# A change to a kernel

A Trainium2 kernel in raw Bass. Each change is traced through the code before it is run; then its result is given, and at the end why.

## The inputs

From the reference program:

~~~python
D_MODEL = 2048
BATCH = 1
SEQ = 256
DEPTH = 1
GRID_W = 64
CTX_LEN = 256
GLA_HEADS = 8
GLA_DK = 64
GLA_DV = 128
GLA_RANK = 16
GLA_TAU = 16.0
GLA_CHUNK = 64
DIFF_HEADS = 8
DIFF_DQK = 64
DIFF_DV = 128
D_FF = 5632
CONV_W = 3
Q_BLOCK = 128
ROPE_THETA = 10000.0
EPS = 1e-6
GLA_QK = GLA_HEADS * GLA_DK
GLA_V = GLA_HEADS * GLA_DV
DIFF_QK = DIFF_HEADS * 2 * DIFF_DQK
DIFF_V = DIFF_HEADS * DIFF_DV
IN_SIZES = [GLA_QK, GLA_QK, GLA_V, GLA_V, GLA_RANK, GLA_RANK, DIFF_QK, DIFF_QK, DIFF_V]
D_IN = sum(IN_SIZES)
IN_OFFSETS = [int(v) for v in np.cumsum(IN_SIZES)[:-1]]
MEM_LEN = 256
NEG_BIG = 1e9
MLA_HEADS = 8
MLA_NOPE = 128
MLA_ROPE = 64
MLA_V = 128
MLA_Q_RANK = 512
MLA_KV_RANK = 512
NSA_HEADS = 4
NSA_DK = 192
NSA_DV = 128
CMP_LEN = 32
CMP_STRIDE = 16
SLC_LEN = 64
SLC_TOPN = 16
WIN = 512
MEM_HEADS = 4
MEM_DH = 128
MLA_WIDTH = MLA_HEADS * MLA_V
NSA_WIDTH = NSA_HEADS * NSA_DV
MEM_WIDTH = MEM_HEADS * MEM_DH
MIX_WIDTH = MLA_WIDTH + NSA_WIDTH + MEM_WIDTH
def setup_inputs(seed=0):
    out = dict(first_inputs(seed))
    for name, value in second_inputs(seed + 1).items():
        if name != "x":
            out[name + "_2"] = value
    return out
def setup_inputs(seed=0):
    import zlib
    import numpy as np
    out = dict(_drawn_inputs(seed))
    spreads = {}
    factors = {'b_ada': 3.055,
     'norm1_w': 4.773,
     'b_a_f': 3.277,
     'b_a_b': 3.605,
     'gla_onorm_w': 8.0,
     'diff_qnorm_w': 8.0,
     'diff_knorm_w': 8.0,
     'lambda_q1': 6.512,
     'lambda_k1': 8.0,
     'lambda_q2': 6.924,
     'lambda_k2': 8.0,
     'diff_onorm_w': 8.0,
     'b_gate': 8.0,
     'norm2_w': 3.852,
     'conv_b': 8.0,
     'norm_g_2': 8.0,
     'q_norm_g_2': 8.0,
     'kv_norm_g_2': 8.0,
     'cmp_pe_k_2': 22.737,
     'cmp_pe_v_2': 64.0,
     'cmp_w1k_2': 5.479,
     'cmp_w2k_2': 5.324,
     'mem_norm_g_2': 8.0,
     'final_norm_g_2': 31.215}
    for name, (base, spread) in spreads.items():
        noise = np.random.default_rng([zlib.crc32(name.encode()), seed]).standard_normal(out[name].shape)
        drawn = base * np.exp(spread * noise) if base else spread * noise
        out[name] = __import__('jax').numpy.asarray(drawn.astype(out[name].dtype))
    for name, factor in factors.items():
        out[name] = (out[name] * factor).astype(out[name].dtype)
    return out
~~~

## The kernel

This version passes the check below. Parts that the changes do not touch are left out, as marked.

~~~python
import math
from contextlib import ExitStack
import numpy as np
import concourse.bass as bass
from concourse import mybir
F32 = mybir.dt.float32
ACT = mybir.ActivationFunctionType
ALU = mybir.AluOpType
AXX = mybir.AxisListType.X
P = 128
T = 256
D = 2048
KD = D // P
# ... lines 14 to 16 left out
GC = 16
# ... lines 18 to 30 left out
VROW, _at = {}, 0
for _n, _c in VECTORS:
    VROW[_n] = _at
    _at += _c
for _a, _b in HALF_ROWS:
    VROW[_a] = _at
    _at += 1
# ... lines 38 to 50 stand in the diff
        a, n = CCOL[name]
        c[:, a:a + n] = np.asarray(value, np.float32).reshape(P, n)
    p = np.arange(P)
    put("ident", np.eye(P))
    put("ones", np.ones((P, P)))
# ... lines 56 to 78 left out
    rel = tok[None, None, :] - q[:, :, None]
# ... lines 80 to 84 left out
    put("cmprel", np.where(ok, crel, MASKED))
    put("cmpmask", ok)
    blk = p[:, None, None] // 16 == np.arange(8)[None, :, None]
    io = np.arange(16)[None, None, :]
# ... lines 89 to 97 stand in the diff
    return [(w, r * kp, min(kt, n - r), kp, col, width, step) for r in range(0, n, kt)]
def phases():
# ... lines 100 to 116 stand in the diff
    phase("up", KF // 4, [(panel("w_up", 0, step=512), (0,)), (panel("w_up", DFF, step=512), (1,))])
    phase("down", 2, [(panel("w_down", 0, rows=DFF, step=1024), (0,)), (panel("w_down", 512, rows=DFF, step=1024), (1,))])
    phase("mem", 1, [(panel("w_mem_kv_2", 0), (0,)), (panel("w_mem_kv_2", 512), (1,))])
    jobs = [(panel("w_in_2", c, w, kt=min(16, SLOT_WORDS // w)), (n % 2,)) for n, (_, c, w) in enumerate(IN2)]
    phase("in2", 1, jobs)
# ... lines 122 to 131 left out
class Stream:
# ... lines 133 to 139 left out
        for name, (iters, jobs) in self.phases.items():
# ... lines 141 to 159 left out
    def iters(self, name):
        return self.phases[name][0]
# ... lines 162 to 170 left out
    def first(self, name, job):
# ... lines 172 to 175 left out
    def set_uses(self, name, i, job, s):
        _, _, _, _, _, uses, per_set = self.info[name]
        before = sum(s in sets for _, sets in self.phases[name][1][:job])
        return i * per_set[s] + (uses[s] + before + 1)
def build(nc, dram, out_dram, x_spill):
    st = Stream()
    ctx = ExitStack()
    with ctx:
        def sb(name, shape):
            return ctx.enter_context(nc.sbuf_tensor(name, shape, F32))
        sems = {}
        def S(name):
            if name not in sems:
                sems[name] = ctx.enter_context(nc.semaphore(name))
            return sems[name]
# ... lines 191 to 207 stand in the diff
            return psum[:, b * 512 + a:b * 512 + a + n]
        def two_banks(n):
            return psum[:, 6 * 512:8 * 512].rearrange("p (a b) -> p a b", a=2)[:, :, 0:n]
        def set_of(s):
# ... lines 212 to 217 stand in the diff
        def cut(flat, *shape):
            if len(shape) == 2:
# ... lines 220 to 223 left out
        def area(at, *shape):
            return cut(big[:, at:at + int(np.prod(shape))], *shape)
        def carea(at, *shape):
            return cut(hC[:, :, :].rearrange("p a b -> p (a b)")[:, at:at + int(np.prod(shape))], *shape)
        def larea(at, *shape):
            return cut(hL[:, :, :].rearrange("p a b -> p (a b)")[:, at:at + int(np.prod(shape))], *shape)
        vstage = area(0, 5, P)
# ... lines 231 to 236 stand in the diff
        asum = area(5120, 2, 512)
        qx = area(6144, 4, T)
        gr = area(7168, 8, T)
        dq = area(9216, 8, T)
# ... lines 241 to 248 left out
        pd = [carea(0, GC, 8, GC), carea(2048, GC, 8, GC)]
# ... lines 250 to 305 left out
        def _(sp):
            def load(name, i, c, j):
                w, row0, kt, kp, col, width, step = c
# ... lines 309 to 311 left out
                rows = dram[w][row0:row0 + kt * kp, :].rearrange("(k p) n -> p k n", p=kp)
# ... lines 313 to 325 left out
                sp.wait_ge(S("out_copied"), 4 * (t + 1))
                sp.dma_start(out_dram[0, t * P:(t + 1) * P, :], onat[:, t, :]).then_inc(S("out_stored"), 16)
# ... lines 328 to 334 stand in the diff
                done = 0
                while done < n:
# ... lines 337 to 360 left out
            for t in range(2):
                pool.dma_start(nat[:, t, :], dram["x"][0, t * P:(t + 1) * P, :]).then_inc(S(f"tokens_loaded{t}"), 16)
# ... lines 363 to 365 left out
            pool.memset(wup[:, :, :], 0.0).then_inc(S("wup_cleared"), 1)
            pool.wait_ge(S("wup_cleared"), 1)
            pool.dma_start(wup[0:16, 0, :], dram["w_a_up_f"]).then_inc(S("wup_loaded"), 16)
            pool.dma_start(wup[16:32, 1, :], dram["w_a_up_b"]).then_inc(S("wup_loaded"), 16)
# ... lines 370 to 372 left out
            pool.memset(area(KC, 5632), 0.0).then_inc(S("kc_cleared"), 1)
            pool.wait_ge(S("diff_pv_done"), 8)
# ... lines 375 to 380 stand in the diff
            pool.dma_start(w2k[0:96, :, :], dram["cmp_w2k_2"].rearrange("(h p) n -> p h n", p=96)
                           ).then_inc(S("cmp_loaded"), 16)
            pool.dma_start(w2v[:, :], dram["cmp_w2v_2"]).then_inc(S("cmp_loaded"), 16)
            pool.dma_start(pek[0:32, :], dram["cmp_pe_k_2"]).then_inc(S("cmp_loaded"), 16)
            pool.dma_start(pev[0:32, :], dram["cmp_pe_v_2"]).then_inc(S("cmp_loaded"), 16)
# ... lines 386 to 401 left out
        def _(pe):
            mm = nc.tensor.matmul
            def gemm(name, i, job, products):
                chunks, sets = st.phases[name][1][job]
                started, k0, j0 = set(), 0, st.first(name, job)
                for q, (_, _, kt, kp, _, width, _) in enumerate(chunks):
                    s = st.slot(name, j0 + q)
                    pe.wait_ge(S(f"slot_loaded{s}"), st.landed(name, i, j0 + q))
                    if q == 0:
                        for k in sets:
                            pe.wait_ge(S(f"set_read{k}"), st.set_uses(name, i, job, k))
                    slot = ring[0:kp, s, 0:kt * width].rearrange("p (k n) -> p k n", k=kt)
                    todo = [products(k0 + k, slot[:, k, :]) for k in range(kt)]
                    for m in range(len(todo[0])):
                        for k in range(kt):
                            out, b, lhsT, rhs = todo[k][m]
                            last = mm(out, lhsT, rhs, start=b not in started,
                                      stop=q == len(chunks) - 1 and k == kt - 1, skip_group_check=True)
                            started.add(b)
                    k0 += kt
                    last.then_inc(S("chunks_multiplied"), 1)
            def features(s, act, width=512, m=P):
                def products(k, w):
                    return [(set_of(s)[0:min(m, width - c), n * T:(n + 1) * T], (s, n // 2),
                             w[:, c:min(c + m, width)], act[:, k, :])
                            for n, c in enumerate(range(0, width, m))]
                return products
            def tokens(s, act, width=512):
                def products(k, w):
                    return [(set_of(s)[:, t * 512:t * 512 + width], (s, t), act[:, k, t * P:(t + 1) * P], w)
                            for t in range(2)]
# ... lines 433 to 443 left out
            for s in range(2):
                pe.sem_inc(S(f"set_read{s}"), 1)
            pe.wait_ge(S("consts_loaded"), 16)
            pe.wait_ge(S("vectors_loaded"), 16 * NVEC_DMAS)
            for n in range(5):
                rows = min(P, NVEC - n * P)
# ... lines 450 to 459 left out
            pe.wait_ge(S("vectors_copied"), 1)
# ... lines 461 to 477 stand in the diff
            gemm("gla_in", 0, 2, both(tokens(0, hL), tokens(1, hC)))
            gemm("gla_in", 0, 3, both(features(0, hL, 32), features(1, hC, 32)))
            gemm("gla_in", 0, 4, features(0, hL))
            pe.wait_ge(S("set_read0"), st.set_uses("gla_in", 0, 4, 0))
            pe.wait_ge(S("set_read1"), st.set_uses("dk_in", 0, 0, 1))
# ... lines 483 to 491 left out
            for n in range(8):
# ... lines 493 to 501 left out
                for h in range(2):
                    head = 2 * (n // 2) + h
                    for t in range(2):
                        last = mm(bank(7, 0, P)[64 * h:64 * h + 64, :], kst[:, n % 2, 1, t * P + 64 * h:t * P + 64 * h + 64],
                                  gv[:, 2 + t, head * P:(head + 1) * P], start=t == 0, stop=t == 1)
# ... lines 507 to 512 stand in the diff
                    pe.wait_ge(S("gla_normed"), p)
                else:
                    pe.wait_ge(S("states_copied"), 8)
                for h in range(2):
                    first = True
                    for d in range(2):
                        for b in BLOCKS[d]:
                            keys, tok = kc(d, b)
                            lo, hi = key_range(d, b)
                            for t in range(2):
                                if hi > t * P and lo < (t + 1) * P:
                                    last = mm(bank(4 + h, t * T + GC * b, GC),
                                              keys[64 * h:64 * h + 64, t * P - tok:(t + 1) * P - tok],
                                              qx[64 * h:64 * h + 64, 2 + d, GC * b:GC * (b + 1)],
# ... lines 527 to 538 stand in the diff
                    for t in range(2):
                        mm(bank(6 + h, 0, T), gv[:, t, head * P:(head + 1) * P], asum[:, h, t * T:(t + 1) * T],
                           start=t == 0, stop=False)
                    for d in range(2):
                        last = mm(bank(6 + h, 0, T), smem[64 * h:64 * h + 64, 2 * p + d, :],
                                  qx[64 * h:64 * h + 64, d, :], start=False, stop=d == 1)
# ... lines 545 to 560 stand in the diff
                n = 512 if g < 4 else T
                src = dq[:, 2 * g:2 * g + 2, :].rearrange("p a b -> p (a b)") if g < 4 else dk[:, g - 4, 0, :]
                mm(bank(6 + g % 2, 0, n), C("rot16"), src, start=True, stop=True).then_inc(S("qk_rotated"), 1)
# ... lines 564 to 599 left out
            for g in range(4):
# ... lines 601 to 603 left out
                mm(bank(4 + g % 2), C("ones"), dsq[:, g % 2, :], start=True, stop=True).then_inc(S("diff_summed"), 1)
# ... lines 605 to 611 left out
            pe.wait_ge(S("merged"), st.iters("merge") + 1)
# ... lines 613 to 616 left out
            sums(bank(4, 0, T), C("ones"), hC, KD).then_inc(S("x1_summed"), 1)
# ... lines 618 to 621 left out
            pe.wait_ge(S("ffn_hidden"), st.iters("up") + 1)
# ... lines 623 to 635 left out
            sums(bank(6, 0, T), C("ones"), sq2, KD).then_inc(S("mem_summed"), 1)
            pe.wait_ge(S("x2_squared"), 1)
            sums(bank(7, 0, T), C("ones"), hL, KD).then_inc(S("x2_summed"), 1)
# ... lines 639 to 642 left out
            for n, (name, _, width) in enumerate(IN2):
# ... lines 644 to 652 left out
                if name == "ckv":
                    for v in range(2):
                        pe.wait_ge(S("lowrank_squared"), v + 1)
                        sums(bank(4 + v, 0, T), C("ones"), rtmpsq[v], 4).then_inc(S("lowrank_summed"), 1)
# ... lines 657 to 675 left out
            for n in range(5):
                if n == 0:
                    for s in range(2):
                        pe.wait_ge(S(f"set_read{s}"), st.set_uses("ukv", 0, s, s))
# ... lines 680 to 682 left out
                mm(bank(4 + n % 2, 0, T), C("rot32"), src, start=True, stop=True).then_inc(S("rope_rotated"), 1)
# ... lines 684 to 693 left out
            for s in range(2):
                pe.wait_ge(S(f"set_read{s}"), st.set_uses("out2", 0, s, s))
# ... lines 696 to 768 left out
            sums(bank(4, 0, T), C("ones"), hC, KD).then_inc(S("x3_summed"), 1)
# ... lines 770 to 778 left out
        def _(act):
            A = nc.scalar.activation
            roots = 0
            def copy(out, in_, scale=1.0):
                return A(out, in_, ACT.Copy, scale=scale)
            def job_done(name, i, job):
                act.wait_ge(S("chunks_multiplied"), st.done(name, i, job))
            def rsqrt(v):
                nonlocal roots
                roots += 1
                act.wait_ge(S("variance_ready"), roots)
# ... lines 790 to 805 stand in the diff
                t, g = n // 4, n % 4
                act.wait_ge(S("x_in_psum"), n + 1)
                dst = xT0 if t < 2 else cT0
                copy(dst[:, 4 * g:4 * g + 4, (t % 2) * P:(t % 2 + 1) * P],
                     bank(4 + n % 2).rearrange("p (a b) -> p a b", a=4)).then_inc(S("x_transposed"), 1)
            act.drain()
            A(hL[:, :, :], xT0, ACT.Square).then_inc(S("x_squared"), 1)
# ... lines 813 to 819 stand in the diff
                for k in range(KD):
                    last = A(h[:, k, :], h[:, k, :], ACT.Identity, bias=ada[:, k, n:n + 1],
                             scale=amod[:, n, k:k + 1])
                last.then_inc(S("h_ready"), 1)
            def feature_tiles(dst, s, scale=1.0, n=4, m=P):
                return copy(dst, set_of(s)[0:m, 0:n * T].rearrange("p (a b) -> p a b", a=n), scale)
            act.wait_ge(S("x_spilled"), 16)
            job_done("gla_in", 0, 0)
            for s in range(2):
                feature_tiles(gk[:, :, s, :], s).then_inc(S(f"set_read{s}"), 1)
            for job in (1, 2):
                job_done("gla_in", 0, job)
                for s in range(2):
                    copy(gv[:, 2 * s:2 * s + 2, (job - 1) * 512:job * 512],
                         set_of(s).rearrange("p (a b) -> p a b", a=2)).then_inc(S(f"set_read{s}"), 1)
            job_done("gla_in", 0, 3)
            for s in range(2):
                copy(ga[:, s * T:(s + 1) * T], set_of(s)[0:32, 0:T]).then_inc(S(f"set_read{s}"), 1)
            job_done("gla_in", 0, 4)
            feature_tiles(gq, 0, 0.125).then_inc(S("set_read0"), 1)
            for d in range(2):
# ... lines 841 to 852 left out
                A(ztmp, ztmp, ACT.Ln, bias=1.0).then_inc(S("z_log"), 1)
            for job in range(2):
                job_done("dk_in", 0, job)
                for s in range(2):
                    feature_tiles(dk[:, 4 * job:4 * job + 4, s, :], s).then_inc(S(f"set_read{s}"), 1)
            def ctx_decay(n):
# ... lines 859 to 861 left out
                if d == 0:
                    A(kst[:, 0, 0, :], bufs[0][:, p, 1, 1:257], ACT.Exp, scale=-1 / TAU,
                      bias=refs[:, 0, 2 * p + 1, 16:17]).then_inc(S("ctx_decay"), 1)
                else:
                    A(kst[:, 1, 0, :], bufs[1][:, p, 1, 0:256], ACT.Exp, scale=1 / TAU).then_inc(S("ctx_decay"), 1)
            act.wait_ge(S("refs_ready"), 2)
            ctx_decay(0)
            for n in range(8):
# ... lines 870 to 874 left out
                copy(kst[:, n % 2, 1, :], bank(6, 0, T)).then_inc(S("ctx_keys_copied"), 1)
            for job in range(2):
                job_done("dv_in", 0, job)
# ... lines 878 to 884 stand in the diff
                else:
                    act.wait_ge(S("gla_out_ready"), p)
                A(qx[:, 0, :], bufs[0][:, p, 0, 1:257], ACT.Exp, scale=1 / TAU)
                A(qx[:, 1, :], bufs[1][:, p, 0, 0:256], ACT.Exp, scale=-1 / TAU, bias=small[:, 8 + p:9 + p])
                act.wait_ge(S("q_gaps"), p + 1)
                A(qx[:, 2:4, :], qx[:, 2:4, :], ACT.Exp, scale=1 / TAU).then_inc(S("q_decay"), 1)
                for d in range(2):
                    for b in BLOCKS[d]:
                        keys, tok = kc(d, b)
                        lo, hi = key_range(d, b)
                        if d == 0:
                            src, sc, ref = bufs[0][:, p, 0, 1 + lo:1 + hi], -1 / TAU, refs[:, 0, 2 * p, b:b + 1]
# ... lines 897 to 934 stand in the diff
                act.wait_ge(S("diff_max_ready"), n + 1)
                if n >= 4:
                    act.wait_ge(S("diff_probs_transposed"), (n - 4) // 2 + 1)
                A(dp[:, n % 4, :], bank(4 + n % 2), ACT.Exp, scale=0.125, bias=small[:, 20 + n % 4:21 + n % 4],
                  accum_out=small[:, 24 + n % 4:25 + n % 4]).then_inc(S("diff_exps"), 1)
            def diff_copy(u):
# ... lines 941 to 946 left out
                if qt == 1:
                    act.wait_ge(S("diff_pv_done"), h + 1)
                    copy(dq[:, h, :], bank(7, 0, T)).then_inc(S("diff_out_copied"), 1)
# ... lines 950 to 962 left out
            with act.Fori(0, st.iters("merge")) as i:
                act.wait_ge(S("merged"), i + 1)
                for b in range(2):
                    job_done("merge", i, 2 * b)
                    for m in range(4):
                        f = i * 4 + (16 * b + m)
                        last = A(gsb[b][:, m, :], set_of(0)[:, m * T:(m + 1) * T], ACT.Exp, scale=-1.0,
                                 bias=nbgate[:, bass.ds(f, 1)])
                    last.then_inc(S("gate_exps"), 1)
            for s in range(2):
                act.wait_ge(S(f"set_read{s}"), st.set_uses("up", 0, s, s))
            A(hC[:, :, :], x1, ACT.Square).then_inc(S("x1_squared"), 1)
# ... lines 975 to 979 left out
            with act.Fori(0, st.iters("up")) as i:
                act.wait_ge(S("ffn_hidden"), i + 1)
                for s in range(2):
                    job_done("up", i, s)
                    for m in range(4):
                        f = i * 4 + (KF * s + m)
                        last = A(ftap[s][:, m, :], set_of(s)[:, m * T:(m + 1) * T], ACT.Identity,
                                 bias=vec[:, bass.ds(f + VROW["conv_b"], 1)],
                                 scale=vec[:, bass.ds(f + (VROW["conv_w"] + 2 * KF), 1)])
                    last.then_inc(S("taps_centred"), 1)
                act.wait_ge(S("set_read0"), st.set_uses("up", i, 1, 0))
                A(fexp, ftap[0], ACT.Exp, scale=-1.0).then_inc(S("ffn_exps"), 1)
# ... lines 992 to 997 left out
            A(sq2, hC[:, :, :], ACT.Square).then_inc(S("mem_squared"), 1)
            for s in range(2):
                act.wait_ge(S(f"set_read{s}"), st.set_uses("mem", 0, s, s))
            A(hL[:, :, :], x1, ACT.Square).then_inc(S("x2_squared"), 1)
# ... lines 1002 to 1004 left out
            feature_tiles(km, 0, ).then_inc(S("set_read0"), 1)
            copy(vm, set_of(1).rearrange("p (a b) -> p a b", a=2)).then_inc(S("set_read1"), 1)
            where = {"z0": zT[:, 0:4, :], "z1": zT[:, 4:8, :], "z2": zT[:, 8:12, :], "z3": zT[:, 12:16, :]}
            for n, (name, _, _) in enumerate(IN2):
# ... lines 1009 to 1025 left out
                elif name == "gn":
                    A(gn[0:12, :], set_of(s)[0:12, 0:T], ACT.Exp, scale=-1.0).then_inc(S(f"set_read{s}"), 1)
# ... lines 1028 to 1032 left out
                last.then_inc(S(f"set_read{s}"), 1)
# ... lines 1034 to 1036 left out
            for n in range(4):
# ... lines 1038 to 1040 left out
                copy(mqr[:, n, :], set_of(s)[:, 2 * T:3 * T], MLA_SCALE).then_inc(S(f"set_read{s}"), 1)
            for n in range(4):
# ... lines 1043 to 1045 left out
                copy(mv[:, :, 256 * n:256 * (n + 1)], set_of(s)[:, 2 * T:4 * T].rearrange("p (a b) -> p a b", a=2)
                     ).then_inc(S(f"set_read{s}"), 1)
# ... lines 1048 to 1050 left out
            A(hexp[:, 32:32 + NCMP], hexp[:, 32:32 + NCMP], ACT.Exp, scale=-1.0).then_inc(S("cmp_exps"), 1)
# ... lines 1052 to 1060 left out
            def copy2(u):
# ... lines 1062 to 1070 left out
                if qt == 1:
                    act.wait_ge(S("out2_ready"), u // 2 + 1)
                    copy(obuf[:, u // 2, :], bank(7, 0, T)).then_inc(S("out2_copied"), 1)
# ... lines 1074 to 1078 left out
            A(area(12032, 4096), area(2304, 4096), ACT.Exp, scale=-1.0).then_inc(S("z_exps"), 1)
            for s in range(2):
                act.wait_ge(S(f"set_read{s}"), st.set_uses("out2", 2, 0, 0) if s == 0 else st.set_uses("out2", 2, 0, 1))
            A(hC[:, :, :], x1, ACT.Square).then_inc(S("x3_squared"), 1)
            rsqrt(rstd[:, 0, 0:T])
            for n in range(8):
                t, g = n // 4, n % 4
                act.wait_ge(S("out_transposed"), n + 1)
                copy(onat[:, t, 512 * g:512 * (g + 1)], bank(6 + n % 2)).then_inc(S("out_copied"), 1)
        @block.vector
        def _(dve):
# ... lines 1090 to 1092 left out
            def variance(out, sums, n):
                ts(out, sums, 1.0 / n, EPS, ALU.mult, ALU.add).then_inc(S("variance_ready"), 1)
# ... lines 1095 to 1098 left out
            def plus_one_over(x):
                ts(x, x, 1.0, None, ALU.add)
                dve.drain()
                v.reciprocal(x, x)
# ... lines 1103 to 1108 stand in the diff
            dve.drain()
            ts(nbgate[:, :], V("b_gate", 0, 32), -1.0, None, ALU.mult)
            ts(small[:, 5:6], V("diff_onorm_w"), 1.0 - LAM_INIT, None, ALU.mult)
# ... lines 1112 to 1118 stand in the diff
                variance(rstd[:, n, 0:T], bank(6 + n, 0, T), D)
            for n, (h, x) in enumerate(((hL, xT0), (hC, cT0))):
                rsqrt_wait()
                tt(h[:, :, :], x, rstd[:, n, 0:T].unsqueeze(1).to_broadcast([P, KD, T]), ALU.mult
# ... lines 1123 to 1128 stand in the diff
            for d in range(2):
# ... lines 1130 to 1156 left out
            def gla_prepare(p):
# ... lines 1158 to 1179 left out
                def gaps(e):
                    d, t = e // 2, e % 2
                    if 4 * p + e >= 2:
                        dve.wait_ge(S("gla_diag_summed"), 4 * p + e - 1)
# ... lines 1184 to 1190 left out
                def pairs(e):
# ... lines 1192 to 1198 left out
                    tt(pd[e % 2], pd[e % 2], q, ALU.mult).then_inc(S("gla_diag_ready"), 1)
# ... lines 1200 to 1205 left out
            def gla_finish(p):
                dve.wait_ge(S("gla_blocks_done"), p + 1)
                dve.wait_ge(S("gla_diag_summed"), 4 * p + 4)
                if p:
                    dve.wait_ge(S("gla_out_ready"), p)
                for h in range(2):
                    parts = []
                    for d, mask in enumerate(("mask_f", "mask_b")):
                        diag = bank(6, 64 * d, 64).rearrange("p (t i h) -> p t i h", t=2, i=GC)[:, :, :, h]
                        part = rstd[:, 1, d * T:(d + 1) * T].rearrange("p (t b i) -> p t b i", t=2, b=8)
                        tt(part, diag.unsqueeze(2).to_broadcast([P, 2, 8, GC]),
                           C(mask).rearrange("p (t b i) -> p t b i", t=2, b=8), ALU.mult)
                        parts.append(rstd[:, 1, d * T:(d + 1) * T])
                    v.tensor_copy(asum[:, h, :], bank(4 + h))
                    dve.drain()
                    quads = asum[:, h, :].rearrange("p (a b) -> p a b", a=4)[:, 0:4:3, :]
                    for d in range(2):
                        last = tt(quads, quads, parts[d].rearrange("p (a b) -> p a b", a=2), ALU.add)
                        if d == 0:
                            dve.drain()
                    last.then_inc(S("gla_scores_ready"), 1)
                    dve.drain()
                dve.wait_ge(S("gla_summed"), p + 1)
                variance(rstd[:, 0, :], bank(4), P)
                rsqrt_wait()
                stt(yg[:, 2 * p:2 * p + 2, :], two_banks(T), V("gla_onorm_w"),
                    rstd[:, 0, :].rearrange("p (a b) -> p a b", a=2), ALU.mult, ALU.mult).then_inc(S("gla_normed"), 1)
# ... lines 1233 to 1241 left out
            for g in range(12):
# ... lines 1243 to 1260 left out
                tt(src[:, 0:n], dmul[:, g % 2, 0:n], rs[:, 0:n], ALU.add).then_inc(S("qk_done"), 1)
# ... lines 1262 to 1264 left out
            ts(small[:, 4:5], small[:, 4:5], -LAM_INIT, None, ALU.add).then_inc(S("lambda_done"), 1)
# ... lines 1266 to 1297 left out
            with dve.Fori(0, st.iters("merge")) as i:
                for b in range(2):
                    dve.wait_ge(S("gate_exps"), i * 2 + (b + 1))
                    ts(gsb[b], gsb[b], 1.0, None, ALU.add).then_inc(S("set_read0"), 1)
# ... lines 1302 to 1305 left out
                    dst = mT[:, bass.ds(i * 4, 4), :]
                    proj = set_of(1).rearrange("p (a b) -> p a b", a=4)
                    if b == 0:
                        tt(dst, gsb[0], proj, ALU.mult).then_inc(S("set_read1"), 1)
                    else:
# ... lines 1311 to 1316 stand in the diff
                    dve.wait_ge(S("chunks_multiplied"), st.done("out", i, job))
                    for m in range(4):
                        f = i * 8 + (4 * job + m)
                        last = stt(x1[:, bass.ds(f, 1), :].rearrange("p a b -> p (a b)"), set_of(job)[:, m * T:(m + 1) * T],
                                   ada[:, bass.ds(f + 32, 1), 0], x0[:, bass.ds(f, 1), :].rearrange("p a b -> p (a b)"),
                                   ALU.mult, ALU.add)
                    last.then_inc(S(f"set_read{job}"), 1)
# ... lines 1324 to 1329 left out
            with dve.Fori(0, st.iters("up")) as i:
                for s in range(2):
# ... lines 1332 to 1344 left out
                    last.then_inc(S(f"set_read{s}"), 1)
# ... lines 1346 to 1349 left out
                tt(fh[:, bass.ds(i * 4, 4), :], ftap[0], ftap[1], ALU.mult).then_inc(S("ffn_hidden"), 1)
            with dve.Fori(0, st.iters("down")) as i:
                for job in range(2):
# ... lines 1353 to 1358 left out
                    last.then_inc(S(f"set_read{job}"), 1)
# ... lines 1360 to 1366 left out
            variance(rstd[:, 1, 0:T], bank(7, 0, T), D)
            rsqrt_wait()
# ... lines 1369 to 1374 stand in the diff
                variance(rstd[:, n, 0:T], bank(4 + n, 0, T), 512)
            for n, (x, gain, done) in enumerate(((cq, "q_norm_g_2", "cq_normed"), (ckv, "kv_norm_g_2", "ckv_normed"))):
                rsqrt_wait()
                dve.wait_ge(S(f"set_read{n}"), st.set_uses("in2", 0, 2 + n, n))
                gained(x, x, gain, rstd[:, n, 0:T], 4).then_inc(S(done), 1)
            gate_job = [n for n, (name, _, _) in enumerate(IN2) if name == "gn"][0]
            dve.wait_ge(S(f"set_read{gate_job % 2}"), st.set_uses("in2", 0, gate_job, gate_job % 2) + 1)
# ... lines 1382 to 1384 left out
            for n in range(5):
                dve.wait_ge(S("rope_rotated"), n + 1)
                dst = mqr[:, n, :] if n < 4 else kpe
# ... lines 1388 to 1390 left out
                tt(dst, rtmp[:, n % 2, 0:T], rtmp[:, n % 2, T:2 * T], ALU.add).then_inc(S("rope_done"), 1)
# ... lines 1392 to 1395 left out
            for a in range(2):
                for h in range(3):
                    n = 96 if h < 2 else P
                    src = (kcT[0:96, h, :] if h < 2 else vcT).rearrange("p (n b) -> p b n", b=16)[:, :, a:a + NCMP]
                    dst = (kcp[0:96, h, :, :] if h < 2 else vcp)[:, 16 * a:16 * a + 16, :]
# ... lines 1401 to 1403 left out
            def pair(flat):
# ... lines 1405 to 1413 left out
            tt(hidv[:, 0:NCMP], hexp[:, 32:32 + NCMP], set_of(1)[:, 0:NCMP], ALU.mult).then_inc(S("set_read1"), 1)
# ... lines 1415 to 1417 left out
            def max2(u):
# ... lines 1419 to 1425 left out
                if kind != "mem":
# ... lines 1427 to 1429 left out
                    else:
                        rel = C("cmprel")[:, qt * 16:qt * 16 + n] if kind == "cmp" else C("rel")[:, qt * T:qt * T + n]
# ... lines 1432 to 1472 left out
            with dve.Fori(0, st.iters("out2")) as i:
                for job in range(2):
                    dve.wait_ge(S("chunks_multiplied"), st.done("out2", i, job))
                    x = x1[:, bass.ds(i * 8 + 4 * job, 4), :]
                    tt(x, x, set_of(job).rearrange("p (a b) -> p a b", a=4), ALU.add
                       ).then_inc(S(f"set_read{job}"), 1)
# ... lines 1479 to 1481 left out
            gained(hL, x1, "final_norm_g_2", rstd[:, 0, 0:T], KD).then_inc(S("x3_normed"), 1)
# ... lines 1483 to 1488 left out
def kernel(**inputs):
# ... lines 1490 to 1492 left out
    arrays, dram = {}, {}
# ... lines 1494 to 1497 left out
        dram[name] = ap[0] if len(a.shape) == 3 and name not in ("x", "ctx", "mem_2") else ap
    arrays["in_consts"] = shape_constants()
    dram["consts"] = nc.dram_tensor("in_consts", arrays["in_consts"].shape, F32, kind="ExternalInput").ap()
# ... lines 1501 to 1505 left out
~~~

## The check

Each version is built for the chip and then run in the instruction-level simulator with its race detector on. The run must end, and the outputs must be finite and agree with the reference within bounds. A version can fail by a data race, a semaphore race, a deadlock, NaN or inf, wrong values, a read of memory that it has not written, or a refusal by the build. The simulator fills memory that was never written with NaN and refuses most reads of bytes that still belong to an earlier tile.

## Change 1, to the kernel above

~~~diff
--- before.py
+++ after.py
@@ -38,13 +38,14 @@
 NVEC = _at
 NVEC_DMAS = sum((VROW[n] + c - 1) // P - VROW[n] // P + 1 for n, c in VECTORS) + 2 * len(HALF_ROWS)
 CONSTS = [("ident", 128), ("ones", 128), ("blk64", 128), ("rot16", 128), ("rot32", 128), ("cos2d", T), ("sin2d", T),
-          ("cos1d", T), ("sin1d", T), ("rel", 2 * T), ("cmprel", 32), ("cmpmask", 32), ("mask_f", T), ("mask_b", T),
-          ("headind", 2)]
+          ("cmprel", 32), ("cmpmask", 32), ("mask_f", T), ("mask_b", T), ("headind", 2), ("rowsel", 2),
+          ("cos1d", T), ("sin1d", T), ("rel", 2 * T)]
 CCOL, _at = {}, 0
 for _n, _c in CONSTS:
     CCOL[_n] = (_at, _c)
     _at += _c
 NCONST = _at
+NCONST1 = CCOL["cos1d"][0]
 def shape_constants():
     c = np.zeros((P, NCONST), np.float32)
     def put(name, value):
@@ -89,9 +90,11 @@
     jo = p[:, None, None] % 16
     put("mask_f", np.tile((blk & (jo <= io)).reshape(P, 128), (1, 2)))
     put("mask_b", np.tile((blk & (jo >= io)).reshape(P, 128), (1, 2)))
+    put("rowsel", p[:, None] % 32 == np.arange(2)[None, :])
     put("headind", p[:, None] // 64 == np.arange(2)[None, :])
     return c
 SLOTS = 4
+ADA_LATE = 16
 SLOT_WORDS = 2048
 def panel(w, col, width=512, rows=D, kt=4, step=0, kp=P):
     n = rows // kp
@@ -100,17 +103,14 @@
     out = []
     def phase(name, iters, jobs):
         out.append((name, iters, jobs))
-    two = [(panel("w_ada", 0, step=1024), (0,)), (panel("w_ada", 512, step=1024), (1,))]
-    phase("ada_early", 4, two)
+    phase("ada_early", 4, [(panel("w_ada", 0, step=1024), (0,)), (panel("w_ada", 512, step=1024), (1,))])
     phase("gla_in", 1, [(panel("w_in", 512), (0, 1)), (panel("w_in", 1024), (0, 1)), (panel("w_in", 1536), (0, 1)),
                         (panel("w_in", 3072, 32, kt=16), (0, 1)), (panel("w_in", 0), (0,))])
     phase("dk_in", 1, [(panel("w_in", 4128), (0, 1)), (panel("w_in", 4640), (0, 1))])
     phase("dv_in", 1, [(panel("w_in", 5152), (0, 1)), (panel("w_in", 5664), (0, 1))])
     phase("dq_in", 1, [(panel("w_in", 3104), (0,)), (panel("w_in", 3616), (1,)),
                        (panel("w_in", 2048), (0,)), (panel("w_in", 2560), (1,))])
-    late = [(panel("w_ada", 4096, step=1024), (0,)), (panel("w_ada", 4608, step=1024), (1,))]
-    phase("ada_mid", 4, late)
-    phase("ada_late", 4, [(panel("w_ada", 8192, step=1024), (0,)), (panel("w_ada", 8704, step=1024), (1,))])
+    phase("ada_late", 1, [(panel("w_ada", 4096 + 512 * n), (n % 2,)) for n in range(ADA_LATE)])
     phase("merge", 4, [(panel("w_gate", 0, step=512), (0,)), (panel("w_proj_gla", 0, rows=1024, step=512), (1,)),
                        (panel("w_gate", D, step=512), (0,)), (panel("w_proj_diff", 0, rows=1024, step=512), (1,))])
     phase("out", 2, [(panel("w_out", 0, step=1024), (0,)), (panel("w_out", 512, step=1024), (1,))])
@@ -191,17 +191,18 @@
         ring = sb("ring", [P, SLOTS, SLOT_WORDS])
         hL = sb("hL", [P, KD, T])
         hC = sb("hC", [P, KD, T])
-        cst = sb("cst", [P, NCONST])
+        cst = sb("cst", [P, NCONST1])
         vec = sb("vec", [P, NVEC])
         ada = sb("ada", [P, 96, 2])
-        csil = sb("csil", [P, KD, 2])
+        csil = sb("csil", [P, KD, 32])
         ctmp = sb("ctmp", [P, 32])
         amod = sb("amod", [P, 3, KD])
         nbgate = sb("nbgate", [P, 32])
         rstd = sb("rstd", [P, 2, 512])
         small = sb("small", [P, 64])
         refs = sb("refs", [P, 2, 8, 17])
-        wup = sb("wup", [32, 2, 512])
+        shared = sb("shared", [P, 2, 512])
+        wup = shared[0:32, :, :]
         big = sb("big", [P, 30240])
         psum = ctx.enter_context(nc.psum_tensor("psum", [P, 8 * 512], F32))
         def bank(b, a=0, n=512):
@@ -212,6 +213,8 @@
             return psum[:, s * 1024:s * 1024 + 1024]
         def C(name, parts=P):
             a, n = CCOL[name]
+            if a >= NCONST1:
+                return shared[0:parts, :, :].rearrange("p a b -> p (a b)")[:, a - NCONST1:a - NCONST1 + n]
             return cst[0:parts, a:a + n]
         def V(name, k=0, n=1):
             return vec[:, VROW[name] + k:VROW[name] + k + n]
@@ -231,6 +234,7 @@
         nat = area(1024, 4, D)
         xT0 = area(9216, KD, T)
         cT0 = area(13312, KD, T)
+        rows_early = area(17408, 2, 512)
         gq = area(0, 4, T)
         gk = area(1024, 4, 2, T)
         gv = area(3072, 4, 1024)
@@ -328,7 +332,8 @@
             sp.wait_ge(S("out_stored"), 32)
         @block.gpsimd
         def _(pool):
-            pool.dma_start(cst[:, :], dram["consts"]).then_inc(S("consts_loaded"), 16)
+            pool.dma_start(cst[:, :], dram["consts"][:, 0:NCONST1]).then_inc(S("consts_loaded"), 16)
+            pool.memset(csil[:, :, :], 0.0).then_inc(S("csil_cleared"), 1)
             nvec = 0
             def rows_in(row, n, view):
                 nonlocal nvec
@@ -375,6 +380,8 @@
             pool.dma_start(x0[:, :, :], x_spill).then_inc(S("x_back"), 16)
             for s in range(2):
                 pool.wait_ge(S(f"set_read{s}"), st.set_uses("up", 0, s, s))
+            pool.dma_start(shared[:, :, :].rearrange("p a b -> p (a b)"), dram["consts"][:, NCONST1:NCONST]
+                           ).then_inc(S("consts2_loaded"), 16)
             for t in range(2):
                 pool.dma_start(memnat[:, t, :], dram["mem_2"][0, t * P:(t + 1) * P, :]).then_inc(S("mem_loaded"), 16)
             pool.wait_ge(S("chunks_multiplied"), st.done("in2", 0, len(IN2) - 1))
@@ -461,17 +468,29 @@
             for n, sq in enumerate((hL, hC)):
                 pe.wait_ge(S("x_squared"), n + 1)
                 sums(bank(6 + n, 0, T), C("ones"), sq, KD).then_inc(S("x_summed"), 1)
-            def ada_panel(s):
-                def products(k, w):
-                    return [(set_of(s)[:, 2 * m:2 * m + 2], (s, 0), w[:, m * P:(m + 1) * P], csil[:, k, :])
-                            for m in range(4)]
-                return products
-            def ada_loop(name):
-                with pe.Fori(0, st.iters(name)) as i:
-                    for job in range(2):
-                        gemm(name, i, job, ada_panel(job))
+            def ada_rows(name, i, job):
+                s = job % 2
+                gemm(name, i, job, lambda k, w: [
+                    (bank(2 * s)[32 * (k % 4):32 * (k % 4) + 32, :], (s, k % 4), csil[:, k, :], w)])
+            def ada_fold(s, rows, n):
+                pe.wait_ge(S("ada_rows_copied"), n)
+                for m in range(4):
+                    last = mm(bank(2 * s + 1, 2 * m, 2), rows[:, s, m * P:(m + 1) * P], C("rowsel"),
+                              start=True, stop=True)
+                last.then_inc(S("ada_folded"), 1)
+            def ada_late(first, last):
+                for n in range(first, last):
+                    ada_rows("ada_late", 0, n)
+                    if n:
+                        ada_fold((n - 1) % 2, shared, 8 + n)
+                if last == ADA_LATE:
+                    ada_fold((ADA_LATE - 1) % 2, shared, 8 + ADA_LATE)
             pe.wait_ge(S("c_activated"), 1)
-            ada_loop("ada_early")
+            with pe.Fori(0, st.iters("ada_early")) as i:
+                for job in range(2):
+                    ada_rows("ada_early", i, job)
+                for job in range(2):
+                    ada_fold(job, rows_early, i * 2 + (job + 1))
             pe.wait_ge(S("h_ready"), 2)
             gemm("gla_in", 0, 0, both(features(0, hL), features(1, hC)))
             gemm("gla_in", 0, 1, both(tokens(0, hL), tokens(1, hC)))
@@ -507,6 +526,15 @@
                 last.then_inc(S("states_ready"), 1)
             for job in range(2):
                 gemm("dv_in", 0, job, both(tokens(0, hL), tokens(1, hC)))
+            def gla_diagonals(p, first):
+                if p and not first:
+                    pe.wait_ge(S("gla_normed"), p)
+                for e in (first, first + 1):
+                    pe.wait_ge(S("gla_diag_ready"), 4 * p + e + 1)
+                    for io in range(GC):
+                        last = mm(bank(6, (e * GC + io) * 2, 2), pd[e % 2][:, io, :, :].rearrange("p b j -> p (b j)"),
+                                  C("headind"), start=True, stop=True)
+                    last.then_inc(S("gla_diag_summed"), 1)
             def gla_pair(p):
                 pe.wait_ge(S("gla_operands_ready"), p + 1)
                 if p:
@@ -527,12 +555,7 @@
                                               start=first, stop=True, skip_group_check=True)
                                     first = False
                 last.then_inc(S("gla_blocks_done"), 1)
-                for e in range(4):
-                    pe.wait_ge(S("gla_diag_ready"), 4 * p + e + 1)
-                    for io in range(GC):
-                        last = mm(bank(6, (e * GC + io) * 2, 2), pd[e % 2][:, io, :, :].rearrange("p b j -> p (b j)"), C("headind"),
-                                  start=True, stop=True)
-                    last.then_inc(S("gla_diag_summed"), 1)
+                gla_diagonals(p, 2)
                 pe.wait_ge(S("gla_scores_ready"), 2 * p + 2)
                 for h in range(2):
                     head = 2 * p + h
@@ -545,16 +568,19 @@
                 last.then_inc(S("gla_out_ready"), 1)
                 pe.wait_ge(S("gla_squared"), p + 1)
                 mm(bank(4), C("ones"), rstd[:, 1, :], start=True, stop=True).then_inc(S("gla_summed"), 1)
-            gla_pair(0)
-            for job in range(4):
-                gemm("dq_in", 0, job, features(job % 2, hL))
-            gla_pair(1)
-            ada_loop("ada_mid")
-            gla_pair(2)
-            ada_loop("ada_late")
-            gla_pair(3)
+            for pair in range(4):
+                for half in range(2):
+                    if pair < 2:
+                        gemm("dq_in", 0, 2 * pair + half, features(half, hL))
+                    else:
+                        ada_late(6 * (pair - 2) + 3 * half, 6 * (pair - 2) + 3 * half + 3)
+                    if half == 0:
+                        gla_diagonals(pair, 0)
+                gla_pair(pair)
             pe.wait_ge(S("gla_normed"), 4)
             for g in range(12):
+                if g % 3 == 0:
+                    ada_late(12 + g // 3, 13 + g // 3)
                 pe.wait_ge(S("qk_squared"), g + 1)
                 mm(bank(4 + g % 2), C("blk64"), dsq[:, g % 2, :], start=True, stop=True).then_inc(S("qk_summed"), 1)
                 pe.wait_ge(S("qk_normed"), g + 1)
@@ -790,16 +816,19 @@
                 A(v, v, ACT.Ln)
                 act.drain()
                 A(v, v, ACT.Exp, scale=-0.5).then_inc(S("rsqrt_done"), 1)
-            def ada_loop(name, tile0):
-                with act.Fori(0, st.iters(name)) as i:
-                    for job in range(2):
-                        job_done(name, i, job)
-                        for m in range(4):
-                            f = i * 8 + (tile0 + 4 * job + m)
-                            last = A(ada[:, bass.ds(f, 1), :].rearrange("p a b -> p (a b)"),
-                                     set_of(job)[:, 2 * m:2 * m + 2], ACT.Identity,
-                                     bias=vec[:, bass.ds(f + VROW["b_ada"], 1)])
-                        last.then_inc(S(f"set_read{job}"), 1)
+            def ada_copy_rows(name, i, job, rows):
+                s = job % 2
+                job_done(name, i, job)
+                copy(rows[:, s, :], bank(2 * s)).then_inc(S("ada_rows_copied"), 1)
+            def ada_keep(s, n, tile):
+                act.wait_ge(S("ada_folded"), n)
+                copy(ada[:, tile, :], bank(2 * s + 1, 0, 8).rearrange("p (a b) -> p a b", a=4)
+                     ).then_inc(S(f"set_read{s}"), 1)
+            def ada_late(n):
+                if n < ADA_LATE:
+                    ada_copy_rows("ada_late", 0, n, shared)
+                if n:
+                    ada_keep((n - 1) % 2, 8 + n, slice(28 + 4 * n, 32 + 4 * n))
             act.wait_ge(S("vectors_copied"), 1)
             A(ctmp[:, :], V("c", 0, 32), ACT.Exp, scale=-1.0).then_inc(S("c_exp"), 1)
             for n in range(16):
@@ -813,7 +842,11 @@
             A(hC[:, :, :], cT0, ACT.Square).then_inc(S("x_squared"), 1)
             rsqrt(rstd[:, 0, 0:T])
             rsqrt(rstd[:, 1, 0:T])
-            ada_loop("ada_early", 0)
+            with act.Fori(0, st.iters("ada_early")) as i:
+                for job in range(2):
+                    ada_copy_rows("ada_early", i, job, rows_early)
+                for job in range(2):
+                    ada_keep(job, i * 2 + (job + 1), bass.ds(i * 8 + 4 * job, 4))
             act.wait_ge(S("h_scaled"), 2)
             act.wait_ge(S("amod_ready"), 1)
             for n, h in enumerate((hL, hC)):
@@ -878,7 +911,12 @@
                 for s in range(2):
                     copy(dv[:, 2 * s:2 * s + 2, job * 512:(job + 1) * 512],
                          set_of(s).rearrange("p (a b) -> p a b", a=2)).then_inc(S(f"set_read{s}"), 1)
-            def gla_prepare(p):
+            def dq_tiles(job):
+                s = job % 2
+                job_done("dq_in", 0, job)
+                dst = (dq, gr)[job // 2]
+                feature_tiles(dst[:, 4 * s:4 * s + 4, :], s).then_inc(S(f"set_read{s}"), 1)
+            def gla_prepare(p, beside):
                 if p == 0:
                     act.wait_ge(S("states_ready"), 8)
                     act.wait_ge(S("kc_cleared"), 1)
@@ -897,38 +935,37 @@
                         else:
                             src, sc, ref = bufs[1][:, p, 0, lo:hi], 1 / TAU, refs[:, 1, 2 * p, b + 1:b + 2]
                         A(keys[:, lo - tok:hi - tok], src, ACT.Exp, scale=sc, bias=ref).then_inc(S("k_decay"), 1)
+                        if b == 7:
+                            beside(d)
                 for e in range(4):
                     act.wait_ge(S("pair_gaps"), 4 * p + e + 1)
                     A(pd[e % 2], pd[e % 2], ACT.Exp, scale=1 / TAU).then_inc(S("pair_decay"), 1)
+                    if e:
+                        beside(1 + e)
+                beside(5)
             def gla_finish(p):
                 act.wait_ge(S("gla_out_ready"), p + 1)
                 A(rstd[:, 1, :].rearrange("p (a b) -> p a b", a=2), two_banks(T), ACT.Square
                   ).then_inc(S("gla_squared"), 1)
                 rsqrt(rstd[:, 0, :])
-            gla_prepare(0)
-            gla_finish(0)
-            for job in range(4):
-                s = job % 2
-                job_done("dq_in", 0, job)
-                dst = (dq, gr)[job // 2]
-                feature_tiles(dst[:, 4 * s:4 * s + 4, :], s).then_inc(S(f"set_read{s}"), 1)
-            gla_prepare(1)
-            gla_finish(1)
-            ada_loop("ada_mid", 32)
-            gla_prepare(2)
-            gla_finish(2)
-            ada_loop("ada_late", 64)
-            gla_prepare(3)
-            gla_finish(3)
+            for pair in range(4):
+                def beside(n, pair=pair):
+                    if pair >= 2:
+                        ada_late(6 * (pair - 2) + n)
+                    elif n in (3, 5):
+                        dq_tiles(2 * pair + n // 4)
+                gla_prepare(pair, beside)
+                gla_finish(pair)
             A(ztmp, area(7168, 2048), ACT.Exp, scale=-1.0).then_inc(S("r_exp"), 1)
             for g in range(12):
                 src = dq[:, 2 * g:2 * g + 2, :] if g < 4 else dk[:, g - 4, :, :]
-                if g == 0:
-                    act.wait_ge(S("set_read1"), st.set_uses("ada_mid", 0, 1, 1))
+                if g % 3 == 0:
+                    ada_late(12 + g // 3)
                 if g >= 2:
                     act.wait_ge(S("qk_summed"), g - 1)
                 A(dsq[:, g % 2, :].rearrange("p (a b) -> p a b", a=2), src, ACT.Square).then_inc(S("qk_squared"), 1)
                 rsqrt(rstd[:, g % 2, :])
+            ada_late(ADA_LATE)
             act.wait_ge(S("lambda_summed"), 1)
             A(small[:, 2:4].unsqueeze(2), two_banks(1), ACT.Exp).then_inc(S("lambda_exps"), 1)
             def diff_exp(n):
@@ -1103,6 +1140,9 @@
                 dve.drain()
             for name in ("merged", "ffn_hidden"):
                 dve.sem_inc(S(name), 1)
+            def modulation_bias(a, b):
+                tt(ada[:, a:b, :], ada[:, a:b, :], V("b_ada", a, b - a).unsqueeze(2).to_broadcast([P, b - a, 2]), ALU.add)
+                dve.drain()
             dve.wait_ge(S("vectors_transposed"), 1)
             v.tensor_copy(vec[:, 0:512], bank(6))
             v.tensor_copy(vec[:, 512:NVEC], bank(7, 0, NVEC - 512)).then_inc(S("vectors_copied"), 1)
@@ -1112,7 +1152,8 @@
             tt(small[:, 0:1], V("lambda_q1"), V("lambda_k1"), ALU.mult).then_inc(S("lambda_products"), 1)
             dve.wait_ge(S("c_exp"), 1)
             plus_one_over(ctmp[:, :])
-            tt(csil[:, :, :].rearrange("p k w -> p w k"), V("c", 0, 32).rearrange("p (w k) -> p w k", w=2),
+            dve.wait_ge(S("csil_cleared"), 1)
+            tt(csil[:, :, 0:2].rearrange("p k w -> p w k"), V("c", 0, 32).rearrange("p (w k) -> p w k", w=2),
                ctmp[:, :].rearrange("p (w k) -> p w k", w=2), ALU.mult).then_inc(S("c_activated"), 1)
             for n in range(2):
                 dve.wait_ge(S("x_summed"), n + 1)
@@ -1123,6 +1164,7 @@
                    ).then_inc(S("h_scaled"), 1)
             for s in range(2):
                 dve.wait_ge(S(f"set_read{s}"), st.set_uses("gla_in", 0, 0, s))
+            modulation_bias(0, 32)
             for n in range(2):
                 last = stt(amod[:, n, :], ada[:, 16:32, n], 1.0, V("norm1_w", 0, 16), ALU.add, ALU.mult)
             last.then_inc(S("amod_ready"), 1)
@@ -1311,6 +1353,7 @@
                         tt(gsb[1], gsb[1], proj, ALU.mult).then_inc(S("set_read1"), 1)
                         dve.drain()
                         tt(dst, dst, gsb[1], ALU.add).then_inc(S("merged"), 1)
+            modulation_bias(32, 96)
             dve.wait_ge(S("x_back"), 16)
             with dve.Fori(0, st.iters("out")) as i:
                 for job in range(2):
@@ -1369,6 +1412,7 @@
             gained(hC, hC, "mem_norm_g_2", rstd[:, 0, 0:T], KD).then_inc(S("mem_ready"), 1)
             rsqrt_wait()
             gained(hL, x1, "norm_g_2", rstd[:, 1, 0:T], KD).then_inc(S("h3_ready"), 1)
+            dve.wait_ge(S("consts2_loaded"), 16)
             ts(causal, C("rel")[:, T:2 * T], -1e20, MASKED, ALU.is_lt, ALU.mult)
             for n in range(2):
                 dve.wait_ge(S("lowrank_summed"), n + 1)
~~~

### Trace

1. Hunks in order.
- CONSTS reordered: `rowsel` added; `cos1d`, `sin1d`, `rel` go last, with `NCONST1` at their start. `put("rowsel")`, `ADA_LATE = 16`.
- Phases: `ada_mid` and `ada_late` become one 16-job phase.
- SBUF: `cst` shrinks, `csil` is 32 wide, `shared` [128,2,512] contains `wup`, `C()` redirects, `rows_early` sits at big 17408.
- Pool: constants are split over two DMAs (`consts2_loaded`) and `csil` is memset (`csil_cleared`).
- PE: `ada_rows` and `ada_fold` (banks 0 to 3), `gla_diagonals` (bank 6), a new interleave of dq_in and ada_late, and four ada jobs inside the 12-trip loop.
- ACT: `ada_copy_rows`, `ada_keep`, `dq_tiles`, `beside`; the g == 0 wait on `set_read1` goes.
- DVE: `modulation_bias` twice, a wait on `csil_cleared`, a wait on `consts2_loaded`.

2. Space and shapes. `cst` loses 1024 words and gains 2. `csil` grows from 32 to 512 words. `shared` takes 1024 words, and the old `wup` had the same free size. The net is about 540 words fewer. The late constants are 256+256+512 = 1024 words, exactly `shared`. `rows_early` is 17408..18431, starting where `cT0` (13312+4096) ends.

3. Is the row product correct? For chunk rows k = 0..3 the outputs are `bank(2 * s)[32 * (k % 4):...]`, partitions 0, 32, 64 and 96. The operands are a 128x32 stationary `csil[:, k, :]` and a 512-column moving `w`, so the output is one full bank. The keys (s, 0)..(s, 3) each get one start. The Trainium skill's PSUM page says that a first matmul clears bits over the bank times the quadrants it writes, so the four groups do not disturb each other. For k = 4, quadrant 0 accumulates; k = 15 ends in quadrant 3. `stop` is set only for k == 3 of the last chunk, so quadrants 0 to 2 never carry it. The same page says last_mm has no observable effect, and `skip_group_check=True` is passed. All 128 partitions are written before the copy, so no NaN enters the fold.

4. Fold. `rows[:, s, m*P:(m+1)*P]` against `rowsel` (p % 32 == 0 or 1) sums the four quadrants for both vectors and gives [128 features, 2] at columns 2m of bank 2s+1. Four single matmuls with start share the bank; clearing bits leaves data alone. Columns 2..31 of `csil` are zero from the memset, and DVE waits on `csil_cleared` before filling 0:2. PE waits on `c_activated`, which follows.

5. Early loop, i = 0: PE runs rows 0, rows 1, fold 0 (rows_copied >= 1), fold 1 (>= 2). ACT runs copy 0, copy 1, keep 0 (folded >= 1), keep 1 (>= 2). At i = 1 rows 0 first needs `set_read0` from keep 0, which followed fold 0, so neither bank 0, bank 1 nor `rows_early` is overwritten early. At i = 3 the counts reach 7 and 8, and the keeps write tiles 24..27 and 28..31. Each job still increments its set once.

6. Late jobs. Fold n-1 waits for 8+n, the count after copy n-1; keep n-1 writes 28+4n, so n = 1 gives 32 and n = 16 gives 92..95. Weight column 4096+512n matches. Can the interleave deadlock? Pair 2: PE does rows 0, rows 1, fold 0, rows 2 (needs keep 0), fold 1, then diagonals 0 and 1. ACT does copy 0 at `beside(0)`, copy 1 and keep 0 at `beside(1)`, decays e = 0 and 1, then copy 2 and keep 1. Decay e = 2 needs gaps(2), which wait for `gla_diag_summed` 4p+1, and PE reaches that without needing copy 2. PE then does rows 3 (keep 1), fold 2, and rows 4 (keep 2, at `beside(3)`). Rows 5 needs keep 3, at `beside(4)`, whose gaps need 4p+2; that is already issued. Keep 4 at `beside(5)` follows fold 4, issued after rows 5. The chain is acyclic.

7. Pair 3 starts with rows 6 (keep 4) and fold 5; rows 7 needs keep 5, given by ACT at `beside(0)`. Indices run 6..11. The g loop adds 12..15 at g = 0, 3, 6, 9. At g = 9 PE does rows 15 (keep 13, from g = 6), fold 14, and fold 15 waiting for 24, which ACT's copy 15 at g = 9 gives. `ada_late(16)` keeps the last. `beside(0)` and `beside(1)` require b == 7 in each `BLOCKS[d]`; that list is not printed.

8. Pairs 0 and 1: PE issues dq job 2p+half; ACT drains at n = 3 and 5, giving 2p and 2p+1. Job 2 needs `set_read0` from `dq_tiles(0)`, already done in pair 0. `dq` is now written inside pair 0's preparation, earlier than before. Another user of 9216..11263 at that time would have to be in left-out declarations.

9. Bank 6 moved earlier. Is the old reader finished? For p > 0, `if p and not first: pe.wait_ge(S("gla_normed"), p)` follows the DVE `stt` on `two_banks`, and `gla_squared` was already awaited. For p = 0 the last bank 6 reader is ACT's copy into `kst`, which PE's state matmuls consume before this point. `states_copied` concerns bank 7, which these diagonals do not touch. The blocks stay in banks 4 and 5.

10. Removed g == 0 wait: it made ACT's own dq copies visible to its Square. Now `ada_late(12)` waits for PE's job 12, and PE had waited on both `set_read` counts, which include the dq reads. The order still holds through PE. The `gr` read by `r_exp` is covered by the ada jobs of pairs 2 and 3.

11. `shared` aliasing. ACT first writes it after job 0 of ada_late, behind the `wup` matmuls in PE order; the TensorE page says matmuls complete in program order. `consts2` is loaded after both `set_uses("up", ...)` waits, which include every late keep and thus every fold. Printed readers are DVE's `causal` and `rel` uses, after `dve.wait_ge(S("consts2_loaded"), 16)`. The rope lines that would use `cos1d` stand later on the same queue, though unprinted.

12. Bias. `modulation_bias(0, 32)` follows the waits for all early keeps and drains before `amod`; ACT reads after `amod_ready`. `modulation_bias(32, 96)` follows merge, whose PE products waited on the late keeps, and precedes the first printed use, `ada[f + 32]` in out. Each tile gets the bias once.

13. `rows_early` against `pool.memset(area(KC, 5632))`: KC and the preceding waits are left out. An overlap would be a race if those waits did not order the two, but no printed line shows one.

14. Weighing: the riskiest new access is the early write of bank 6, closed by the `gla_normed` wait and, for p = 0, by the consumed `kst`. Next is the `shared` reuse, closed by the set waits and `consts2_loaded`. The counts agree from first trip to last. The forecast is that the version passes, with residual risk in the unprinted area map.

Verdict before the run: it passes the check (chance of passing: 83 in 100).

### Result

The version passed the check.

## Why change 1 passed

A near version deadlocked:

~~~text
DeadlockException: Deadlock detected!
simulate(): machine quiescent with 50 timeline(s) still parked — deadlock:
  core 0 I-1040: parked on SemWait { wait: SyncWait { sync_type: semaphore, id: 120, ant_name: Some("diff_pv_done"), wait_mode: sem_ge_imm, wait_value: Some(8), wait_reg: None }, receive_overhead_ns: 8 }
  core 0 I-272: parked on SemWait { wait: SyncWait { sync_type: semaphore, id: 100, ant_name: Some("chunks_multiplied"), wait_mode: sem_ge_imm, wait_value: Some(106), wait_reg: None }, receive_overhead_ns: 0 }
[cut]
~~~

From that version to this one:

~~~diff
--- before.py
+++ after.py
@@ -527,4 +527,13 @@
             for job in range(2):
                 gemm("dv_in", 0, job, both(tokens(0, hL), tokens(1, hC)))
+            def gla_diagonals(p, first):
+                if p and not first:
+                    pe.wait_ge(S("gla_normed"), p)
+                for e in (first, first + 1):
+                    pe.wait_ge(S("gla_diag_ready"), 4 * p + e + 1)
+                    for io in range(GC):
+                        last = mm(bank(6, (e * GC + io) * 2, 2), pd[e % 2][:, io, :, :].rearrange("p b j -> p (b j)"),
+                                  C("headind"), start=True, stop=True)
+                    last.then_inc(S("gla_diag_summed"), 1)
             def gla_pair(p):
                 pe.wait_ge(S("gla_operands_ready"), p + 1)
@@ -547,10 +556,5 @@
                                     first = False
                 last.then_inc(S("gla_blocks_done"), 1)
-                for e in range(4):
-                    pe.wait_ge(S("gla_diag_ready"), 4 * p + e + 1)
-                    for io in range(GC):
-                        last = mm(bank(6, (e * GC + io) * 2, 2), pd[e % 2][:, io, :, :].rearrange("p b j -> p (b j)"), C("headind"),
-                                  start=True, stop=True)
-                    last.then_inc(S("gla_diag_summed"), 1)
+                gla_diagonals(p, 2)
                 pe.wait_ge(S("gla_scores_ready"), 2 * p + 2)
                 for h in range(2):
@@ -566,9 +570,11 @@
                 mm(bank(4), C("ones"), rstd[:, 1, :], start=True, stop=True).then_inc(S("gla_summed"), 1)
             for pair in range(4):
-                if pair < 2:
-                    for job in (2 * pair, 2 * pair + 1):
-                        gemm("dq_in", 0, job, features(job % 2, hL))
-                else:
-                    ada_late(6 * (pair - 2), 6 * (pair - 1))
+                for half in range(2):
+                    if pair < 2:
+                        gemm("dq_in", 0, 2 * pair + half, features(half, hL))
+                    else:
+                        ada_late(6 * (pair - 2) + 3 * half, 6 * (pair - 2) + 3 * half + 3)
+                    if half == 0:
+                        gla_diagonals(pair, 0)
                 gla_pair(pair)
             pe.wait_ge(S("gla_normed"), 4)
@@ -935,5 +941,7 @@
                     act.wait_ge(S("pair_gaps"), 4 * p + e + 1)
                     A(pd[e % 2], pd[e % 2], ACT.Exp, scale=1 / TAU).then_inc(S("pair_decay"), 1)
-                    beside(2 + e)
+                    if e:
+                        beside(1 + e)
+                beside(5)
             def gla_finish(p):
                 act.wait_ge(S("gla_out_ready"), p + 1)
~~~

The place that could most easily have broken is the wait loop between PE, ACT and DVE in pairs 2 and 3.

In the near version PE issued all six `ada_late` jobs before `gla_pair`, which held every diagonal matmul. Job 5 needs `set_read1` from keep 3. ACT gave that at `beside(4)`, after the e = 2 `pair_decay`. That decay waits on `pair_gaps`, whose DVE `gaps(2)` waits for `gla_diag_summed` 4p+1. PE would raise it only after job 5, which closes the cycle.

`if half == 0: gla_diagonals(pair, 0)` now supplies 4p+1 and 4p+2 after jobs 0 to 2, so `gaps(2)` and `gaps(3)` can run. Keep 3, now after e = 3, no longer waits on anything that PE issues behind job 5. The rule comes from the code's in-order waits.

The message likely fits. Counting printed chunks, job 4 ends at 32+17+8+8+16+20 = 101. A parked wait for 106 is one past that if the semaphore starts primed by four ring slots, which is unprinted. The message does not name the engine of I-272. `diff_pv_done` >= 8 is a downstream victim.

Bank 6 is used earlier too. For p > 0 `pe.wait_ge(S("gla_normed"), p)` guards it; for p = 0 the consumed `kst` copies do.

The trace in hindsight. The forecast was right. Step 6 decided it: it walked copies, keeps, folds and diagonals of pair 2 and found that the e = 2 and e = 3 gaps need 4p+1 and 4p+2, issued before jobs 3 to 5. That is the cycle the near version closed. Step 6 rests partly on left-out DVE lines for when `pair_gaps` is raised. Step 7 left open whether `BLOCKS[d]` contains 7, step 8 other users of `dq`'s area, step 9 took `states_copied` to concern bank 7 from unprinted lines, step 11 left the rope readers of `cos1d`, and step 13 left `rows_early` against KC. The pass settles these for the simulated run only; it settles nothing about the chip.

To carry over. When jobs that share PSUM sets are interleaved with a second producer and consumer chain on the same in-order engines, list each engine's order and check that the release a job needs does not sit behind a wait that only a later instruction on the job's own engine can satisfy.
